# Chunked tail of the encoder step: last gate tile, final RMS norm and output stores

A Trainium2 kernel in raw Bass, reviewed for correctness before it was run.

## The reference

~~~python
import math, functools
import jax, jax.numpy as jnp
from jax import lax
import numpy as np
D_MODEL = 1024
BATCH = 1
SEQ = 1024
DEPTH = 1
DEC_BATCH = 1
DEC_SEQ = 32
PAST_LEN = 1024
CHUNK = 64
LEFT_CHUNKS = 8
BAND_PAST = LEFT_CHUNKS * CHUNK
BAND = BAND_PAST + CHUNK
D_ATTN = D_MODEL // 2
HEAD_DIM = 64
N_HEADS = D_ATTN // HEAD_DIM
REL_CLIP = 128
N_REL = 2 * REL_CLIP + 1
D_POOL = D_MODEL // 2
POOL_WINDOWS = (2, 4, 8, 16)
N_POOL_GRP = len(POOL_WINDOWS)
POOL_GRP = D_POOL // N_POOL_GRP
POOL_PAD = max(POOL_WINDOWS) - 1
N_BRANCH = 2
IN_COLS = D_POOL + 3 * D_ATTN + N_BRANCH * D_MODEL
D_FF = 2816
CONV_W = 3
PLE_DIM = 256
EPS = 1e-6
NEG_INF = -1e30
kernel_name = "hybrid_pool_chunkattn_streaming_encoder_step"
def rmsnorm(x, g):
    xf = x.astype(jnp.float32)
    y = xf * lax.rsqrt(jnp.mean(xf * xf, axis=-1, keepdims=True) + EPS)
    return (y * g.astype(jnp.float32)).astype(x.dtype)
def pool_mixer(u, buf, pos0, w_grp, scale):
    B, L, _ = u.shape
    full = jnp.concatenate([buf, u], axis=1)
    ff = full.astype(jnp.float32)
    cs = jnp.concatenate([jnp.zeros_like(ff[:, :1]), jnp.cumsum(ff, axis=1)], axis=1)
    pos = pos0 + jnp.arange(L, dtype=jnp.int32)
    means = []
    for g, w in enumerate(POOL_WINDOWS):
        sl = slice(g * POOL_GRP, (g + 1) * POOL_GRP)
        end = cs[:, POOL_PAD + 1:POOL_PAD + 1 + L, sl]
        start = cs[:, POOL_PAD + 1 - w:POOL_PAD + 1 - w + L, sl]
        cnt = jnp.minimum(pos + 1, w).astype(jnp.float32)[None, :, None]
        means.append((end - start) / cnt)
    d = (jnp.concatenate(means, axis=-1) - u.astype(jnp.float32)).astype(u.dtype)
    d = d.reshape(B, L, N_POOL_GRP, POOL_GRP)
    y = jnp.einsum('blgc,gcd->blgd', d, w_grp).reshape(B, L, D_POOL) * scale
    return y, full[:, -POOL_PAD:]
def band_attend(q, k, v, q_pos, k_pos, k_valid, rel_bias):
    s = jnp.einsum('bqhd,bkhd->bhqk', q, k).astype(jnp.float32) * (HEAD_DIM ** -0.5)
    rel = jnp.clip(q_pos[:, None] - k_pos[None, :], -REL_CLIP, REL_CLIP) + REL_CLIP
    s = s + rel_bias[:, rel].astype(jnp.float32)[None]
    s = jnp.where(k_valid[None, None, None, :], s, NEG_INF)
    p = jax.nn.softmax(s, axis=-1)
    return jnp.einsum('bhqk,bkhd->bqhd', p.astype(v.dtype), v)
def chunk_attention_prompt(q, k, v, rel_bias):
    B, L, H, Dh = q.shape
    n_chunks = L // CHUNK
    pad = jnp.zeros((B, BAND_PAST, H, Dh), k.dtype)
    k_pad = jnp.concatenate([pad, k], axis=1)
    v_pad = jnp.concatenate([pad, v], axis=1)
    def one_chunk(c):
        start = c * CHUNK
        q_c = lax.dynamic_slice_in_dim(q, start, CHUNK, axis=1)
        k_b = lax.dynamic_slice_in_dim(k_pad, start, BAND, axis=1)
        v_b = lax.dynamic_slice_in_dim(v_pad, start, BAND, axis=1)
        q_pos = start + jnp.arange(CHUNK, dtype=jnp.int32)
        k_pos = start - BAND_PAST + jnp.arange(BAND, dtype=jnp.int32)
        return band_attend(q_c, k_b, v_b, q_pos, k_pos, k_pos >= 0, rel_bias)
    out = lax.map(one_chunk, jnp.arange(n_chunks, dtype=jnp.int32))
    out = jnp.moveaxis(out, 0, 1).reshape(B, L, H * Dh)
    keep = min(BAND_PAST, L)
    return out, k[:, L - keep:], v[:, L - keep:]
def chunk_attention_sample(q, k, v, cache_k, cache_v, rel_bias):
    B, L, H, Dh = q.shape
    n_c = cache_k.shape[1]
    k_all = jnp.concatenate([cache_k, k], axis=1)
    v_all = jnp.concatenate([cache_v, v], axis=1)
    q_pos = PAST_LEN + jnp.arange(L, dtype=jnp.int32)
    k_pos = jnp.concatenate([PAST_LEN - n_c + jnp.arange(n_c, dtype=jnp.int32), q_pos])
    out = band_attend(q, k_all, v_all, q_pos, k_pos, k_pos >= 0, rel_bias).reshape(B, L, H * Dh)
    return out, k, v
def conv_ffn(h, buf, w_up, w_dw, b_dw, w_down):
    L = h.shape[1]
    up = h @ w_up
    a, b = jnp.split(up, 2, axis=-1)
    full = jnp.concatenate([buf, a], axis=1)
    conv = b_dw + sum(full[:, t:t + L] * w_dw[t] for t in range(CONV_W))
    y = (jax.nn.gelu(conv) * b) @ w_down
    return y, full[:, -(CONV_W - 1):]
def trunk_layer(x, p_i, pool_buf, conv_buf, pos0, attn_fn, lw):
    (g_mix, w_in, b_gate, w_pool_grp, pool_scale, w_pool_proj, w_attn_proj, w_out,
     g_ffn, w_up, w_dw, b_dw, w_down, g_ple, w_ple, w_ple_gate) = lw
    B, L, _ = x.shape
    h = rmsnorm(x, g_mix)
    z = h @ w_in
    u, q, k, v, gl = jnp.split(
        z, [D_POOL, D_POOL + D_ATTN, D_POOL + 2 * D_ATTN, D_POOL + 3 * D_ATTN], axis=-1)
    g_pool, g_attn = jnp.split(jax.nn.sigmoid(gl + b_gate), 2, axis=-1)
    pool_out, new_pool = pool_mixer(u, pool_buf, pos0, w_pool_grp, pool_scale)
    attn_out, new_k, new_v = attn_fn(q.reshape(B, L, N_HEADS, HEAD_DIM),
                                     k.reshape(B, L, N_HEADS, HEAD_DIM),
                                     v.reshape(B, L, N_HEADS, HEAD_DIM))
    merged = g_pool * (pool_out @ w_pool_proj) + g_attn * (attn_out @ w_attn_proj)
    x = x + merged @ w_out
    ffn_out, new_conv = conv_ffn(rmsnorm(x, g_ffn), conv_buf, w_up, w_dw, b_dw, w_down)
    x = x + ffn_out
    x = x + (p_i @ w_ple) * jax.nn.sigmoid(rmsnorm(x, g_ple) @ w_ple_gate)
    return x, new_pool, new_k, new_v, new_conv
def setup_inputs(seed: int = 0) -> dict:
    key = jax.random.key(seed)
    ks = jax.random.split(key, 32)
    def nrm(k, shape, scale=1.0):
        return jax.random.normal(k, shape, jnp.float32) * scale
    n_cache_att = min(BAND_PAST, PAST_LEN)
    return {
        "x_prompt": nrm(ks[0], (BATCH, SEQ, D_MODEL)),
        "x_sample": nrm(ks[1], (DEC_BATCH, DEC_SEQ, D_MODEL)),
        "cache_pool": nrm(ks[2], (DEPTH, DEC_BATCH, POOL_PAD, D_POOL)),
        "cache_k": nrm(ks[3], (DEPTH, DEC_BATCH, n_cache_att, N_HEADS, HEAD_DIM)),
        "cache_v": nrm(ks[4], (DEPTH, DEC_BATCH, n_cache_att, N_HEADS, HEAD_DIM)),
        "cache_ffn_conv": nrm(ks[5], (DEPTH, DEC_BATCH, CONV_W - 1, D_FF)),
        "p_prompt": nrm(ks[6], (DEPTH, BATCH, SEQ, PLE_DIM)),
        "p_sample": nrm(ks[7], (DEPTH, DEC_BATCH, DEC_SEQ, PLE_DIM)),
        "g_mix": 1.0 + nrm(ks[8], (DEPTH, D_MODEL), 0.02),
        "w_in": nrm(ks[9], (DEPTH, D_MODEL, IN_COLS), D_MODEL ** -0.5),
        "b_gate": nrm(ks[10], (DEPTH, N_BRANCH * D_MODEL), 0.02),
        "w_pool_grp": nrm(ks[11], (DEPTH, N_POOL_GRP, POOL_GRP, POOL_GRP), POOL_GRP ** -0.5),
        "pool_scale": 1.0 + nrm(ks[12], (DEPTH, D_POOL), 0.02),
        "rel_bias": nrm(ks[13], (DEPTH, N_HEADS, N_REL), 0.5),
        "w_pool_proj": nrm(ks[14], (DEPTH, D_POOL, D_MODEL), D_POOL ** -0.5),
        "w_attn_proj": nrm(ks[15], (DEPTH, D_ATTN, D_MODEL), D_ATTN ** -0.5),
        "w_out": nrm(ks[16], (DEPTH, D_MODEL, D_MODEL), D_MODEL ** -0.5),
        "g_ffn": 1.0 + nrm(ks[17], (DEPTH, D_MODEL), 0.02),
        "w_up": nrm(ks[18], (DEPTH, D_MODEL, 2 * D_FF), D_MODEL ** -0.5),
        "w_dw": nrm(ks[19], (DEPTH, CONV_W, D_FF), CONV_W ** -0.5),
        "b_dw": nrm(ks[20], (DEPTH, D_FF), 0.02),
        "w_down": nrm(ks[21], (DEPTH, D_FF, D_MODEL), D_FF ** -0.5),
        "g_ple": 1.0 + nrm(ks[22], (DEPTH, D_MODEL), 0.02),
        "w_ple": nrm(ks[23], (DEPTH, PLE_DIM, D_MODEL), PLE_DIM ** -0.5),
        "w_ple_gate": nrm(ks[24], (DEPTH, D_MODEL, D_MODEL), D_MODEL ** -0.5),
        "g_final": 1.0 + nrm(ks[25], (D_MODEL,), 0.02),
    }
def reference(x_prompt, x_sample, cache_pool, cache_k, cache_v, cache_ffn_conv, p_prompt, p_sample,
              g_mix, w_in, b_gate, w_pool_grp, pool_scale, rel_bias, w_pool_proj, w_attn_proj, w_out,
              g_ffn, w_up, w_dw, b_dw, w_down, g_ple, w_ple, w_ple_gate, g_final):
    xp, xs = x_prompt, x_sample
    B = xp.shape[0]
    pool_p, k_p, v_p, conv_p = [], [], [], []
    pool_s, k_s, v_s, conv_s = [], [], [], []
    for i in range(DEPTH):
        lw = (g_mix[i], w_in[i], b_gate[i], w_pool_grp[i], pool_scale[i], w_pool_proj[i],
              w_attn_proj[i], w_out[i], g_ffn[i], w_up[i], w_dw[i], b_dw[i], w_down[i],
              g_ple[i], w_ple[i], w_ple_gate[i])
        xp, a1, a2, a3, a4 = trunk_layer(
            xp, p_prompt[i],
            jnp.zeros((B, POOL_PAD, D_POOL), xp.dtype),
            jnp.zeros((B, CONV_W - 1, D_FF), xp.dtype),
            0,
            functools.partial(chunk_attention_prompt, rel_bias=rel_bias[i]),
            lw)
        pool_p.append(a1); k_p.append(a2); v_p.append(a3); conv_p.append(a4)
        xs, b1, b2, b3, b4 = trunk_layer(
            xs, p_sample[i], cache_pool[i], cache_ffn_conv[i], PAST_LEN,
            functools.partial(chunk_attention_sample, cache_k=cache_k[i], cache_v=cache_v[i],
                              rel_bias=rel_bias[i]),
            lw)
        pool_s.append(b1); k_s.append(b2); v_s.append(b3); conv_s.append(b4)
    y_prompt = rmsnorm(xp, g_final)
    y_sample = rmsnorm(xs, g_final)
    new_pool_prompt = jnp.stack(pool_p)
    new_k_prompt = jnp.stack(k_p)
    new_v_prompt = jnp.stack(v_p)
    new_conv_prompt = jnp.stack(conv_p)
    new_pool_sample = jnp.stack(pool_s)
    new_k_sample = jnp.stack(k_s)
    new_v_sample = jnp.stack(v_s)
    new_conv_sample = jnp.stack(conv_s)
    return (y_prompt, y_sample, new_pool_prompt, new_k_prompt, new_v_prompt, new_conv_prompt,
            new_pool_sample, new_k_sample, new_v_sample, new_conv_sample)
_drawn_inputs = setup_inputs
def setup_inputs(seed=0):
    import zlib
    import numpy as np
    out = dict(_drawn_inputs(seed))
    spreads = {}
    factors = {'g_mix': 2.901,
     'b_gate': 8.0,
     'pool_scale': 6.29,
     'g_ffn': 7.713,
     'b_dw': 16.109,
     'g_ple': 200.0,
     'g_final': 21.464,
     'cache_k': 6.64,
     'cache_v': 5.557,
     'p_prompt': 3.446,
     'p_sample': 3.397,
     'w_ple': 3.37,
     'w_ple_gate': 4.854}
    for name, (base, spread) in spreads.items():
        noise = np.random.default_rng([zlib.crc32(name.encode()), seed]).standard_normal(out[name].shape)
        drawn = base * np.exp(spread * noise) if base else spread * noise
        out[name] = __import__('jax').numpy.asarray(drawn.astype(out[name].dtype))
    for name, factor in factors.items():
        out[name] = (out[name] * factor).astype(out[name].dtype)
    return out
~~~

## The kernel before

This version passed the check below.

Parts that the change does not touch are left out, as marked.

~~~python
from contextlib import ExitStack
import numpy as np
import concourse.bass as bass
from concourse import mybir
ALU = mybir.AluOpType
ACT = mybir.ActivationFunctionType
F32 = mybir.dt.float32
F32R = mybir.dt.float32r
P = 128
D_MODEL = 1024
SEQ = 1024
NEW = 32
T = SEQ + NEW
CH = 3
CW = T // CH
KT = D_MODEL // P
HEAD = 64
PAIRS = D_MODEL // 2 // P
CHUNK = 64
PAST = 512
BAND = PAST + P
QT = SEQ // P
REL_CLIP = 128
N_REL = 2 * REL_CLIP + 1
LINE = PAST + P + REL_CLIP
WINDOWS = (2, 4, 8, 16)
PAD = 16
HIST = max(WINDOWS) - 1
UW = PAD + SEQ + PAD + NEW
SAMPLE_U = PAD + SEQ + PAD
FF = 2816
FT = FF // P
GROUPS = FT // 2
AW = 2 + SEQ + 2 + NEW
SAMPLE_A = 2 + SEQ + 2
CWID = AW - 2
PLE = 256
EPS = 1e-6
SCALE = HEAD ** -0.5
MASKED = -1e30
BIG = 3.0e38
S_PAIR = 0
S_GATE = 4 * PAIRS
S_OUT = S_GATE + 3 * KT
S_FFN = S_OUT + KT
S_PLE = S_FFN + 6 * GROUPS
S_PGATE = S_PLE + 2
TILES = S_PGATE + KT
J_FIRST = 1
J_POOL = J_FIRST + 2
J_GATE = J_POOL + PAIRS - 2
J_OUT = J_GATE + 4 * KT
J_FFN = J_OUT + KT
J_GROUP = J_FFN + 5
J_DOWN = J_GROUP + 12 * (GROUPS - 1)
J_PLE = J_DOWN + KT
J_NORM3 = J_PLE + KT
J_PGATE = J_NORM3 + 1
J_NORM4 = J_PGATE + KT
TILE_UNITS = 2 * (QT + 1)
OTILES = QT + 1
UNITS = PAIRS * TILE_UNITS
OUTS = PAIRS * OTILES
CHUNKS = CH * S_GATE
FIRST_CHUNKS = 3 * CH
VT_PARTS = 3
VT_SLOTS = (7, 9, 11)
def blocks_of(t):
    return min(PAST // P + 1, t + 1)
def tile_at(s):
    if s >= S_GATE:
        return s
    if s >= 3 * PAIRS:
        return 4 * (s - 3 * PAIRS) + 3
    return 4 * (s // 3) + (2, 1, 0)[s % 3]
def bank_of(d):
    return d if d < 2 * CH else d % 2
def slot_turns():
    vt = {(0, a): a for a in range(VT_PARTS)}
    ot = {}
    n_turns = VT_PARTS
    for n in range(UNITS + 4):
        i = n % TILE_UNITS
        if n % 2 == 0 and n >= 4:
            ot[n // 2 - 2] = n_turns
            n_turns += 1
        if i in VT_SLOTS and n // TILE_UNITS + 1 < PAIRS:
            vt[n // TILE_UNITS + 1, VT_SLOTS.index(i)] = n_turns
            n_turns += 1
    return ot, vt, n_turns
TURN_OT, TURN_VT, TURNS = slot_turns()
def build(nc, xT, pT, w_stream, w_group, relr, g_cols, bias_cols, pool_cols, dw_cols, ckT, cv, cpoolT, cconvT,
          o_y, o_pool_p, o_pool_s, o_k, o_v, o_conv):
    ctx = ExitStack()
    with ctx:
        line_row = nc.dram_tensor("bias_line", (2 * PAIRS, LINE), F32, kind="Internal").ap()
        line_dram = nc.dram_tensor("bias_lines", (2 * PAIRS, P, LINE), F32, kind="Internal").ap()
        base = (nc.sbuf_base + 63) // 64 * 64
        TB = T * 4
        R0, RA, RB = base, base + 16 * TB, base + 24 * TB
        RU = RB + 16 * TB
        R_END = RU + PAIRS * UW * 4
# ... lines 103 to 113 left out
        R_ACC = cursor[0]
# ... lines 115 to 129 left out
        rinv = fixed("rinv", [4])
        inv_cnt = fixed("inv_cnt", [PAIRS, PAD])
        o_tok = fixed("o_tok", [P])
        assert cursor[0] <= nc.sbuf_usable_end
        h1_hi = at("h1_hi", [KT, T], F32R, R0)
        h1_lo = at("h1_lo", [KT, T], F32R, R0 + 8 * TB)
        m_hi = at("m_hi", [KT, T], F32R, R0)
        m_lo = at("m_lo", [KT, T], F32R, R0 + 8 * TB)
        mid_hi = at("mid_hi", [2, T], F32R, R0)
        mid_lo = at("mid_lo", [2, T], F32R, R0 + 2 * TB)
        FW = 4352
        a_row = at("a_row", [AW], F32, R0 + 4 * TB)
        conv = at("conv", [CWID], F32, R0 + 4 * TB + FW)
        gel = at("gel", [CWID], F32, R0 + 4 * TB + 2 * FW)
        b_row = at("b_row", [T], F32, R0 + 4 * TB + 3 * FW)
        mid = at("mid", [T], F32, R0 + 4 * TB + 3 * FW + TB)
        ple = at("ple", [KT, T], F32, R0)
        gate_sb = at("gate_sb", [T], F32, R0 + 8 * TB)
        p_raw = at("p_raw", [2, T], F32, R0 + 10 * TB)
        p_hi = at("p_hi", [2, T], F32R, R0 + 12 * TB)
        p_lo = at("p_lo", [2, T], F32R, R0 + 14 * TB)
        assert 4 * TB + 3 * FW + 2 * TB <= 10 * TB
        x_in = at("x_in", [KT, T], F32, RA)
        at_hi = at("at_hi", [PAIRS, T], F32R, RA)
        at_lo = at("at_lo", [PAIRS, T], F32R, RA + 4 * TB)
        x_res = at("x_res", [KT, T], F32, RA)
        PAIR_BYTES = 3 * TB + OTILES * P * 4 + 2 * BAND * 4 + 2 * PAST * 4
        qT, kT, vT, v_tok, bias_sb, ck_sb, cv_sb = [], [], [], [], [], [], []
        for k in range(2):
            b = RB + k * PAIR_BYTES
            qT.append(at(f"qT{k}", [T], F32, b))
            kT.append(at(f"kT{k}", [T], F32, b + TB))
            vT.append(at(f"vT{k}", [T], F32, b + 2 * TB))
            v_tok.append(at(f"v_tok{k}", [OTILES, P], F32, b + 3 * TB))
            b += 3 * TB + OTILES * P * 4
            bias_sb.append(at(f"bias_sb{k}", [2, BAND], F32, b))
            ck_sb.append(at(f"ck_sb{k}", [PAST], F32, b + 2 * BAND * 4))
# ... lines 167 to 185 left out
        wg_lo = at("wg_lo", [PAIRS * P], F32R, b + 2 * PAIRS * P * 4)
        assert b + 3 * PAIRS * P * 4 <= RU
        merged = at("merged", [KT, T], F32, RB + 8 * TB)
        h2_hi = at("h2_hi", [KT, T], F32R, RB)
        h2_lo = at("h2_lo", [KT, T], F32R, RB + 8 * TB)
        u_row = at("u_row", [PAIRS, UW], F32, RU)
        ps = ctx.enter_context(nc.psum_tensor("ps", [P, 8 * 512], F32))
        def job_set(n):
            return ps[:, (n % 2) * 1536:(n % 2) * 1536 + 1536].rearrange("p (c n) -> p c n", c=CH)[:, :, 0:CW]
        def by_chunk(ap):
            return ap.rearrange("p (c n) -> p c n", c=CH)
        def bank(n, width=512):
            return ps[:, n * 512:n * 512 + width]
        ps_turn = bank(2)
        ps_s = ps[:, 3 * 512:3 * 512 + BAND]
        ps_pt = ps[:, 5 * 512:5 * 512 + BAND]
        ps_o = bank(7, P)
        ps_norm = [bank(6, CW), bank(7, CW), bank(6, CW)]
        def sem(name):
            return ctx.enter_context(nc.semaphore(name))
        w_loaded = [sem("w_loaded0"), sem("w_loaded1")]
        w_hi_done = sem("w_hi_done")
        w_split = sem("w_split")
        tile_done = sem("tile_done")
        part_done = sem("part_done")
        norm_done = sem("norm_done")
        pool_done = sem("pool_done")
        evacuated = sem("evacuated")
        x_loaded = [sem(f"x_loaded{k}") for k in range(KT)]
        consts_loaded = sem("consts_loaded")
        consts_made = sem("consts_made")
        group_hi = sem("group_hi")
        group_split = sem("group_split")
        pair_loaded = [sem("pair_loaded0"), sem("pair_loaded1")]
        pool_hist_loaded = sem("pool_hist_loaded")
        hi_done = sem("hi_done")
        h_split = sem("h_split")
# ... lines 223 to 254 left out
        m_split = sem("m_split")
        x_again = [sem(f"x_again{k}") for k in range(KT)]
        conv0_done = sem("conv0_done")
        conv1_done = sem("conv1_done")
        conv_done = sem("conv_done")
        gelu_done = sem("gelu_done")
        mid_ready = sem("mid_ready")
        mid_hi_done = sem("mid_hi_done")
        mid_split = sem("mid_split")
        conv_kept = sem("conv_kept")
        p_loaded = sem("p_loaded")
        p_hi_done = sem("p_hi_done")
        p_split = sem("p_split")
        gated = sem("gated")
        x4_ready = sem("x4_ready")
        y_ready = sem("y_ready")
        pool_stored = sem("pool_stored")
        stored = sem("stored")
        block = ctx.enter_context(nc.Block())
        @block.sync
        def _(sp):
            def load_tile(s, k, first=False):
                if not first:
                    sp.wait_ge(w_split, s - 1)
                sp.dma_start(w_raw[k][:], w_stream[tile_at(s) if isinstance(s, int) else s]).then_inc(w_loaded[k], 16)
            def load_pair(j):
                if j >= 2:
                    sp.wait_ge(s_read, TILE_UNITS * (j - 1))
                    sp.wait_ge(pv_done, TILE_UNITS * (j - 1))
                sp.dma_start(ck_sb[j % 2][:], ckT[j]).then_inc(pair_loaded[j % 2], 16)
                sp.dma_start(cv_sb[j % 2][:], cv[j]).then_inc(pair_loaded[j % 2], 16)
                sp.dma_start(bias_sb[j % 2][:], bass.AP(line_dram.tensor, 2 * j * P * LINE + P - 1,
                                                           [[LINE - 1, P], [P * LINE, 2], [1, BAND]])).then_inc(pair_loaded[j % 2], 16)
            def store_kv(j):
                sp.wait_ge(chunk_read, 3 * CH * j + 2 * CH)
                sp.dma_start(o_v[j], vT[j % 2][:, SEQ - PAST:T]).then_inc(kv_stored, 16)
                sp.dma_start(o_k[j], kT[j % 2][:, SEQ - PAST:T]).then_inc(kv_stored, 16)
            sp.dma_start(g_sb[:], g_cols).then_inc(consts_loaded, 16)
            sp.dma_start(x_in[:, 0, :], xT[0]).then_inc(x_loaded[0], 16)
            load_tile(0, 0, first=True)
            load_tile(1, 1, first=True)
            sp.dma_start(line[0:2 * PAIRS, LINE - N_REL:LINE], relr).then_inc(line_loaded, 16)
            for k in range(1, KT):
                sp.dma_start(x_in[:, k, :], xT[k]).then_inc(x_loaded[k], 16)
            sp.wait_ge(line_made, 1)
            sp.dma_start(line_row, line[0:2 * PAIRS, :]).then_inc(line_stored, 16)
            load_tile(2, 0)
            load_tile(3, 1)
            sp.wait_ge(line_stored, 16)
            sp.dma_start(line_dram, line_row[:, None, :].broadcast_to([2 * PAIRS, P, LINE])).then_inc(line_spread, 16)
            for dst, src in ((gate_b[:], bias_cols), (pool_sc[:], pool_cols), (dw[:], dw_cols),
                             (conv_hist[:], cconvT)):
                sp.dma_start(dst, src).then_inc(consts_loaded, 16)
            for g in range(PAIRS):
                sp.dma_start(u_row[:, g, SAMPLE_U - HIST:SAMPLE_U], cpoolT[g]).then_inc(pool_hist_loaded, 16)
            sp.wait_ge(line_spread, 16)
            load_pair(0)
            load_tile(4, 0)
            for j in range(PAIRS):
                store_kv(j)
                if j + 1 < PAIRS:
                    load_pair(j + 1)
                for s in range(3 * j + 5, 3 * j + 8):
                    load_tile(s, s % 2)
            sp.wait_ge(s_read, UNITS)
            sp.wait_ge(pv_done, UNITS)
            sp.dma_start(wg_raw[:], w_group).then_inc(group_loaded, 16)
            load_tile(S_GATE + 1, 1)
            with sp.Fori(S_GATE // 2 + 1, TILES // 2) as i:
                load_tile(2 * i, 0)
                load_tile(2 * i + 1, 1)
        n_consts = 4 + sum(WINDOWS)
        @block.gpsimd
        def _(pool):
            def split(s, i, k, free, count):
                pool.wait_ge(w_loaded[k], 16 * i + 16)
                if free is not None:
                    pool.wait_ge(free, count)
                pool.tensor_tensor(w_hi[k][:], w_raw[k][:], zero[:].broadcast_to([P, KT * P]), ALU.add).then_inc(w_hi_done, 1)
                pool.wait_ge(w_hi_done, s + 1)
                pool.tensor_tensor(w_lo[k][:], w_raw[k][:], w_hi[k][:].bitcast(F32), ALU.subtract).then_inc(w_split, 1)
            pool.memset(ones[:], 1.0).then_inc(consts_made, 1)
            pool.memset(ident[:], 0.0).then_inc(consts_made, 1)
            pool.wait_ge(consts_made, 2)
            pool.affine_select(out=ident[:], in_=ident[:], compare_op=ALU.not_equal, fill=1.0, base=0,
                               pattern=[[-1, P]], channel_multiplier=1).then_inc(consts_made, 1)
            pool.memset(zero[:], 0.0).then_inc(consts_made, 1)
            for g, w in enumerate(WINDOWS):
                for c in range(w - 1):
                    pool.memset(inv_cnt[:, g, c:c + 1], 1.0 / (c + 1)).then_inc(consts_made, 1)
# ... lines 345 to 352 left out
        def _(pe):
            def three(out, w_h, w_l, x_h, x_l, first, last):
                for n, (w, x) in enumerate(((w_h, x_h), (w_h, x_l), (w_l, x_h))):
                    for c in range(CH):
# ... lines 357 to 359 left out
            def chunk_part(s, d, b0, b1):
# ... lines 361 to 369 left out
                return mm
            def product(job, k, x_h, x_l, x0=0, w0=0, n=KT, ready=None):
                if job[0] > J_FIRST:
                    pe.wait_ge(evacuated, job[1])
                for b in range(n):
                    if ready is not None:
# ... lines 376 to 379 left out
                return mm
            def tile_ready(s):
                pe.wait_ge(w_split, s + 1)
            def norm(n, evac, ready):
                pe.wait_ge(acc_done, ready)
                pe.wait_ge(evacuated, evac)
                out = job_set(n)
                for c in range(CH):
                    mm = pe.matmul(out[:, c, :], ones[:], acc[:, c * CW:(c + 1) * CW], start=True, stop=True)
                mm.then_inc(norm_done, 1)
            pe.wait_ge(consts_made, n_consts)
            tile_ready(0)
# ... lines 392 to 502 left out
            for n in range(2):
                tile_ready(S_GATE + n)
                product((J_FIRST + n, J_FIRST + n - 1), n, h1_hi, h1_lo).then_inc(tile_done, 1)
            pe.wait_ge(group_split, 1)
            for g in range(PAIRS):
                pe.wait_ge(evacuated, J_POOL + g - 1)
                pe.wait_ge(d_split, g + 1)
                three(job_set(J_POOL + g), wg_hi[:, g * P:(g + 1) * P], wg_lo[:, g * P:(g + 1) * P],
                      d_hi[g % 2][:], d_lo[g % 2][:], True, True).then_inc(pool_done, 1)
            def gates(j, odd, first=False):
                for n in range(2) if not first else ():
                    s = 3 * j + n + S_GATE
                    tile_ready(s)
                    product((J_GATE + n, J_GATE + n - 1 + 4 * j), (odd + n) % 2, h1_hi, h1_lo).then_inc(tile_done, 1)
                tile_ready(3 * j + 2 + S_GATE)
                product((J_GATE + 2, J_GATE + (2 if first else 1 + 4 * j)), odd % 2, y_hi, y_lo, n=PAIRS
                        ).then_inc(part_done, 1)
                product((J_GATE + 3, J_GATE + 2 + 4 * j), odd % 2, at_hi, at_lo, w0=PAIRS, n=PAIRS).then_inc(tile_done, 1)
            gates(0, 0, first=True)
            gates(1, 1)
# ... lines 523 to 525 left out
            tile_ready(S_OUT)
            product((J_OUT, J_OUT - 1), 0, m_hi, m_lo, ready=(m_split, 1)).then_inc(tile_done, 1)
            tile_ready(S_OUT + 1)
            product((J_OUT + 1, J_OUT), 1, m_hi, m_lo).then_inc(tile_done, 1)
            with pe.Fori(1, KT // 2) as i:
                for k in range(2):
                    tile_ready(2 * i + k + S_OUT)
                    product((J_OUT + k, 2 * i + k + J_OUT - 1), k, m_hi, m_lo).then_inc(tile_done, 1)
            def up(job, s, k, **kw):
                tile_ready(s)
                product(job, k, h2_hi, h2_lo, **kw).then_inc(tile_done, 1)
            def down(job, evac, s, splits):
                pe.wait_ge(mid_split, splits)
                for m in range(KT):
# ... lines 540 to 542 left out
                    product((job + m, evac + m), k, mid_hi, mid_lo, w0=2 * (m % 4), n=2
                            ).then_inc(tile_done if m % 4 == 3 else part_done, 1)
            up((J_FFN + 1, J_FFN), S_FFN, 0, ready=(h_split, KT + 1))
            norm(J_FFN, J_FFN - 1, 2 * (KT - 1))
            up((J_FFN + 2, J_FFN + 1), S_FFN + 1, 1)
            up((J_FFN + 3, J_FFN + 2), S_FFN + 2, 0)
            up((J_FFN + 4, J_FFN + 3), S_FFN + 3, 1)
            with pe.Fori(0, GROUPS - 1) as g:
                s, e = S_FFN + 4 + 6 * g, J_GROUP - 1 + 12 * g
                up((J_GROUP, e), s, 0)
                up((J_GROUP + 1, e + 1), s + 1, 1)
                down(J_GROUP + 2, e + 2, s + 2, 2 * g + 2)
                up((J_GROUP + 10, e + 10), s + 4, 0)
                up((J_GROUP + 11, e + 11), s + 5, 1)
            down(J_DOWN, J_DOWN - 1, S_PLE - 2, FT)
            pe.wait_ge(p_split, 2)
            for m in range(KT):
                if m % 4 == 0:
                    tile_ready(S_PLE + m // 4)
                product((J_PLE + m, J_PLE + m - 1), m // 4, p_hi, p_lo, w0=2 * (m % 4), n=2
                        ).then_inc(tile_done if m % 4 == 3 else part_done, 1)
            norm(J_NORM3, J_NORM3 - 1, 3 * (KT - 1))
            pe.wait_ge(h_split, 3 * KT)
            with pe.Fori(0, KT // 2) as i:
                for k in range(2):
                    tile_ready(2 * i + k + S_PGATE)
                    product((J_PGATE + k, 2 * i + k + J_PGATE - 1), k, h2_hi, h2_lo).then_inc(tile_done, 1)
            norm(J_NORM4, J_NORM4 - 1, 4 * (KT - 1))
        @block.scalar
        def _(act):
            def g_col(which, k):
                return g_sb[:, which * KT + k:which * KT + k + 1]
            def square(x, n):
                if n % KT == 0:
                    act.activation(acc[:], x, ACT.Square).then_inc(sq_done, 1)
                else:
                    if n % KT > 1:
                        act.wait_ge(acc_done, n // KT * (KT - 1) + n % KT - 1)
                    act.activation(tmp[:, 0:T], x, ACT.Square).then_inc(sq_done, 1)
            def root(n, job, evac):
                act.wait_ge(norm_done, n)
                act.wait_ge(evacuated, evac)
                act.activation(by_chunk(rms[:]), job_set(job), ACT.Sqrt, bias=eps[:], scale=1.0 / D_MODEL
                               ).then_inc(root_done, 1)
            act.wait_ge(consts_loaded, 16)
            for k in range(KT):
                act.wait_ge(x_loaded[k], 16)
                act.activation(h1_hi[:, k, :], x_in[:, k, :], ACT.Copy, scale=g_col(0, k)).then_inc(hi_done, 1)
                square(x_in[:, k, :], k)
            for c in range(CH):
# ... lines 593 to 595 left out
            def exponentials(n):
# ... lines 597 to 605 left out
                act.activation(p_sb[n % 2][0:m, 0:nk], s_sb[n % 2][0:m, 0:nk], ACT.Exp, bias=nmax[0:m, c:c + 1],
                               scale=-1.0, accum_out=rsum[0:m, c:c + 1]).then_inc(p_done, 1)
            def read_output(o):
                m = P if o % OTILES < QT else NEW
# ... lines 610 to 613 left out
                for h in range(2):
                    c = (2 * o + h) % 4
                    ins = act.activation(o_tok[0:m, h * HEAD:(h + 1) * HEAD], ps_o[0:m, h * HEAD:(h + 1) * HEAD],
                                         ACT.Copy, scale=rinv[0:m, c:c + 1])
                ins.then_inc(o_read, 1)
            def output_hi(o):
                j, t = o // OTILES, o % OTILES
                m = P if t < QT else NEW
                act.wait_ge(turn_done, TURN_OT[o] + 1)
                act.activation(at_hi[:, j, t * P:t * P + m], ps_turn[:, 0:m], ACT.Copy).then_inc(at_hi_done, 1)
            for n in range(UNITS + 4):
                if n >= 4 and n % 2 == 0:
# ... lines 626 to 633 left out
            act.wait_ge(group_loaded, 16)
            act.activation(wg_hi[:], wg_raw[:], ACT.Copy).then_inc(group_hi, 1)
            def difference_hi(g):
                act.wait_ge(d_ready, g + 1)
                if g > 1:
                    act.wait_ge(pool_done, g - 1)
                act.activation(d_hi[g % 2][:, 0:SEQ], u_row[:, g, PAD:PAD + SEQ], ACT.Copy)
                act.activation(d_hi[g % 2][:, SEQ:T], u_row[:, g, SAMPLE_U:UW], ACT.Copy).then_inc(d_hi_done, 1)
            def pooled_hi(g):
                act.wait_ge(pool_done, g + 1)
                act.activation(by_chunk(y_hi[:, g, :]), job_set(J_POOL + g), ACT.Copy, scale=pool_sc[:, g:g + 1]
                               ).then_inc(y_hi_done, 1)
            def sigmoids(j, evac):
                act.wait_ge(evacuated, evac)
                act.activation(tmp[:, 0:T], tmp[:, 0:T], ACT.Sigmoid, bias=gate_b[:, bass.ds(j, 1)]
                               ).then_inc(gate_out, 1)
                act.wait_ge(evacuated, evac + 1)
                act.activation(acc[:], acc[:], ACT.Sigmoid, bias=gate_b[:, bass.ds(j + KT, 1)]
                               ).then_inc(gate_out, 1)
# ... lines 653 to 659 left out
            with act.Fori(1, KT) as j:
                sigmoids(j, J_GATE + 1 + 4 * j)
            act.wait_ge(tile_done, S_OUT - S_GATE)
            act.wait_ge(merged_ready, KT)
            for k in range(KT):
                act.activation(m_hi[:, k, :], merged[:, k, :], ACT.Copy).then_inc(m_hi_done, 1)
            act.wait_ge(m_split, KT)
            for k in range(KT):
                act.dma_start(x_res[:, k, :], xT[k]).then_inc(x_again[k], 16)
            for k in range(KT):
                act.wait_ge(evacuated, J_OUT + k + 1)
                act.activation(h2_hi[:, k, :], x_res[:, k, :], ACT.Copy, scale=g_col(1, k)).then_inc(hi_done, 1)
                square(x_res[:, k, :], KT + k)
            act.wait_ge(tile_done, S_FFN - S_GATE)
            act.dma_start(p_raw[:], pT).then_inc(p_loaded, 16)
            root(4, J_FFN, J_FFN)
            def ffn_tile(f, slot, evac, downs):
                act.wait_ge(evacuated, evac)
                act.activation(conv[:], a_row[:, 0:CWID], ACT.Identity, bias=dw[:, bass.ds(f + 3 * FT, 1)],
                               scale=dw[:, bass.ds(f, 1)]).then_inc(conv0_done, 1)
                act.activation(conv_new[:, f, 0:2], a_row[:, SEQ:SEQ + 2], ACT.Copy)
                act.activation(conv_new[:, f, 2:4], a_row[:, AW - 2:AW], ACT.Copy).then_inc(conv_kept, 1)
                act.wait_ge(conv_done, f + 1)
                act.activation(gel[:], conv[:], ACT.Gelu_apprx_tanh).then_inc(gelu_done, 1)
                act.wait_ge(mid_ready, f + 1)
                if downs is not None:
                    act.wait_ge(tile_done, downs - S_GATE)
                act.activation(mid_hi[:, slot, :], mid[:], ACT.Copy).then_inc(mid_hi_done, 1)
            ffn_tile(0, 0, J_FFN + 2, None)
            ffn_tile(1, 1, J_FFN + 4, None)
            act.wait_ge(p_loaded, 16)
            for k in range(2):
                act.activation(p_hi[:, k, :], p_raw[:, k, :], ACT.Copy).then_inc(p_hi_done, 1)
            with act.Fori(1, GROUPS) as g:
                for slot in range(2):
                    ffn_tile(2 * g + slot, slot, 12 * g + J_GROUP - 11 + 10 * slot, 6 * g + S_FFN + 2)
            act.wait_ge(conv_kept, FT)
            act.dma_start(o_conv, conv_new[:]).then_inc(stored, 16)
            for k in range(KT):
                act.wait_ge(evacuated, J_DOWN + k + 1)
                act.activation(h2_hi[:, k, :], x_res[:, k, :], ACT.Copy, scale=g_col(2, k)).then_inc(hi_done, 1)
            for k in range(KT):
                square(x_res[:, k, :], 2 * KT + k)
            root(5, J_NORM3, J_NORM3)
            for k in range(KT):
                act.wait_ge(evacuated, J_PGATE + k + 1)
                act.activation(gate_sb[:], gate_sb[:], ACT.Sigmoid).then_inc(gate_out, 1)
                act.wait_ge(x4_ready, k + 1)
                square(x_res[:, k, :], 3 * KT + k)
            root(6, J_NORM4, J_NORM4)
            for k in range(KT):
                act.wait_ge(y_ready, k + 1)
                act.dma_start(o_y[k], x_res[:, k, :]).then_inc(stored, 16)
            act.wait_ge(kv_stored, 32 * PAIRS)
            act.wait_ge(pool_stored, 32)
            act.wait_ge(stored, 16 * (1 + KT))
        @block.vector
        def _(dve):
            def g_col(which, k):
                return g_sb[:, which * KT + k:which * KT + k + 1]
            def input_lo(dst_hi, dst_lo, x, which, k, n):
                dve.wait_ge(hi_done, n + 1)
                dve.scalar_tensor_tensor(out=dst_lo[:, k, :], in0=x[:, k, :], scalar=g_col(which, k),
                                         in1=dst_hi[:, k, :].bitcast(F32), op0=ALU.mult, op1=ALU.subtract
                                         ).then_inc(h_split, 1)
            def add_squares(n):
                if n % KT:
                    dve.wait_ge(sq_done, n + 1)
                    if n % KT > 1:
                        dve.wait_ge(acc_done, n // KT * (KT - 1) + n % KT - 1)
                    dve.tensor_tensor(acc[:], acc[:], tmp[:, 0:T], ALU.add).then_inc(acc_done, 1)
            def invert_rms(n, job):
                dve.wait_ge(root_done, n)
                dve.memset(gap[:], 0.0).then_inc(evacuated, 1)
                dve.reciprocal(rms[:], rms[:]).then_inc(rms_ready, 1)
                dve.wait_ge(rms_ready, n)
                dve.wait_ge(evacuated, job + 1)
            def scaled(dst, job):
                dve.tensor_tensor(by_chunk(dst), job_set(job), by_chunk(rms[:]), ALU.mult).then_inc(evacuated, 1)
            def scaled_row(row, start, sample, job):
                s = job_set(job)
# ... lines 741 to 744 left out
                dve.tensor_tensor(row[:, sample:sample + NEW], s[:, 2, rest:CW], rms[:, SEQ:T], ALU.mult
                                  ).then_inc(evacuated, 1)
            dve.memset(eps[:], EPS).then_inc(evacuated, 1)
            far = slice(0, LINE - N_REL)
            dve.memset(line[0:2 * PAIRS, far], 0.0).then_inc(link, 1)
            dve.wait_ge(line_loaded, 16)
            dve.wait_ge(link, 1)
            dve.tensor_scalar(line[0:2 * PAIRS, far], line[0:2 * PAIRS, far],
                              line[0:2 * PAIRS, LINE - N_REL:LINE - N_REL + 1], None, ALU.add).then_inc(line_made, 1)
            dve.wait_ge(consts_loaded, 16)
            for k in range(KT):
# ... lines 756 to 758 left out
            dve.memset(u_row[:, :, PAD + SEQ:PAD + SEQ + 1], 0.0).then_inc(link, 1)
            def chunk_out(dst, d, factor=None):
                cols = slice(d % CH * CW, (d % CH + 1) * CW)
                dve.wait_ge(chunk_done, d + 1)
                if factor is None:
                    dve.tensor_tensor(dst[:, cols], bank(bank_of(d), CW), rms[:, cols], ALU.mult).then_inc(chunk_read, 1)
                else:
                    dve.scalar_tensor_tensor(out=dst[:, cols], in0=bank(bank_of(d), CW), scalar=factor, in1=rms[:, cols],
                                             op0=ALU.mult, op1=ALU.mult).then_inc(chunk_read, 1)
            def pooled_in(g, d):
                c = d % CH
                dve.wait_ge(chunk_done, d + 1)
                out = bank(bank_of(d), CW)
                if c < CH - 1:
                    dve.tensor_tensor(u_row[:, g, PAD + c * CW:PAD + (c + 1) * CW], out, rms[:, c * CW:(c + 1) * CW],
                                      ALU.mult).then_inc(chunk_read, 1)
                else:
                    rest = SEQ - c * CW
# ... lines 777 to 779 left out
            for c in range(CH):
                dve.wait_ge(root_done, c + 1)
                cols = slice(c * CW, (c + 1) * CW)
                dve.reciprocal(rms[:, cols], rms[:, cols]).then_inc(rms_ready, 1)
                dve.wait_ge(rms_ready, c + 1)
                chunk_out(vT[0], c)
# ... lines 786 to 958 left out
            dve.wait_ge(consts_loaded, 16 * 5)
            def ffn_a(f, s, job, evac, first=False):
                dve.wait_ge(tile_done, s + 1 - S_GATE)
                if not first:
                    dve.wait_ge(conv_kept, f)
                    dve.wait_ge(conv_done, f)
                dve.tensor_copy(a_row[:, SEQ + 2:SEQ + 4], conv_hist[:, f, :])
                scaled_row(a_row, 2, SAMPLE_A, job)
                dve.wait_ge(evacuated, evac + 1)
                dve.wait_ge(conv0_done, f + 1)
                dve.scalar_tensor_tensor(out=conv[:], in0=a_row[:, 1:1 + CWID], scalar=dw[:, bass.ds(f + FT, 1)],
                                         in1=conv[:], op0=ALU.mult, op1=ALU.add).then_inc(conv1_done, 1)
                dve.wait_ge(conv1_done, f + 1)
                dve.scalar_tensor_tensor(out=conv[:], in0=a_row[:, 2:2 + CWID], scalar=dw[:, bass.ds(f + 2 * FT, 1)],
                                         in1=conv[:], op0=ALU.mult, op1=ALU.add).then_inc(conv_done, 1)
            def ffn_b(f, s, job, evac, first=False):
                dve.wait_ge(tile_done, s + 1 - S_GATE)
                scaled(b_row[:], job)
                dve.wait_ge(evacuated, evac + 1)
                dve.wait_ge(gelu_done, f + 1)
                if not first:
                    dve.wait_ge(mid_split, f)
                dve.tensor_tensor(mid[:, 0:SEQ], gel[:, 0:SEQ], b_row[:, 0:SEQ], ALU.mult)
                dve.tensor_tensor(mid[:, SEQ:T], gel[:, SEQ + 2:CWID], b_row[:, SEQ:T], ALU.mult).then_inc(mid_ready, 1)
            def ffn_lo(f, slot):
                dve.wait_ge(mid_ready, f + 1)
# ... lines 985 to 987 left out
            def down_ready(m, s, parts):
                if m % 4 == 3:
                    dve.wait_ge(tile_done, s + m // 4 + 1 - S_GATE)
                else:
                    dve.wait_ge(part_done, parts + 3 * (m // 4) + m % 4 + 1)
# ... lines 993 to 1002 left out
            with dve.Fori(1, GROUPS) as g:
# ... lines 1004 to 1008 left out
                for m in range(KT):
                    down_ready(m, s + 2, 6 * g + KT - 6)
                    add_to_residual(m, J_GROUP + 2 + m)
                dve.wait_ge(evacuated, e + 10)
                ffn_lo(f, 0)
                ffn_a(f + 1, s + 4, J_GROUP + 10, e + 10)
                ffn_b(f + 1, s + 5, J_GROUP + 11, e + 11)
                ffn_lo(f + 1, 1)
            dve.wait_ge(evacuated, J_DOWN)
            for k in range(KT):
                down_ready(k, S_PLE - 2, KT + 6 * (GROUPS - 1))
                add_to_residual(k, J_DOWN + k)
                if k > 0:
                    dve.wait_ge(evacuated, J_DOWN + k)
                    input_lo(h2_hi, h2_lo, x_res, 2, k - 1, 2 * KT + k - 1)
            dve.wait_ge(evacuated, J_DOWN + KT)
            input_lo(h2_hi, h2_lo, x_res, 2, KT - 1, 3 * KT - 1)
            for m in range(KT):
                down_ready(m, S_PLE, KT + 6 * GROUPS)
                dve.tensor_copy(by_chunk(ple[:, m, :]), job_set(J_PLE + m)).then_inc(evacuated, 1)
                add_squares(2 * KT + m)
            invert_rms(5, J_NORM3)
            for k in range(KT):
                dve.wait_ge(tile_done, S_PGATE + k + 1 - S_GATE)
                if k > 0:
                    dve.wait_ge(x4_ready, k)
                scaled(gate_sb[:], J_PGATE + k)
                dve.wait_ge(gate_out, 2 * KT + k + 1)
                dve.tensor_tensor(gate_sb[:], gate_sb[:], ple[:, k, :], ALU.mult).then_inc(gated, 1)
                dve.wait_ge(gated, k + 1)
                dve.tensor_tensor(x_res[:, k, :], x_res[:, k, :], gate_sb[:], ALU.add).then_inc(x4_ready, 1)
                add_squares(3 * KT + k)
            invert_rms(6, J_NORM4)
            dve.wait_ge(x4_ready, KT)
            for k in range(KT):
                dve.scalar_tensor_tensor(out=x_res[:, k, :], in0=x_res[:, k, :], scalar=g_col(3, k), in1=rms[:],
                                         op0=ALU.mult, op1=ALU.mult).then_inc(y_ready, 1)
def blocks(w):
    k, n = w.shape
    return w.reshape(k // P, P, n // P, P).transpose(2, 1, 0, 3)
def weight_stream(i):
    w_in = blocks(i["w_in"][0])
    u, q, k, v = (w_in[n * PAIRS:(n + 1) * PAIRS] for n in range(4))
    gates = w_in[4 * PAIRS:]
    out = []
    for j in range(PAIRS):
        out += [q[j], k[j], v[j], u[j]]
    proj = np.concatenate([blocks(i["w_pool_proj"][0]), blocks(i["w_attn_proj"][0])], axis=2)
    for j in range(KT):
        out += [gates[j], gates[KT + j], proj[j]]
    out += list(blocks(i["w_out"][0]))
    up = blocks(i["w_up"][0])
    down = blocks(i["w_down"][0])
    def two_deep(w, g):
        part = w[:, :, 2 * g:2 * g + 2, :]
# ... lines 1064 to 1075 left out
def kernel(**inputs):
# ... lines 1077 to 1107 left out
    aps = [nc.dram_tensor(n, a.shape, F32, kind="ExternalInput").ap() for n, a in ins.items()]
    aps += [nc.dram_tensor(n, s, F32, kind="ExternalOutput").ap() for n, s in outs.items()]
# ... lines 1110 to 1119 left out
~~~

## The change

The change shortens the serial tail after the last gate product. The last output tile is computed in three token chunks. Each chunk's sum of squares is taken with tokens on partitions, so the square root and reciprocal run on three columns instead of a full row, and the result is spread back over all partitions by a matmul with a diagonal matrix. The final gain is applied to the first seven tiles ahead of time on the scalar engine. Each chunk is stored in two halves from two queues as soon as it is scaled.

~~~diff
--- before.py
+++ after.py
@@ -55,9 +55,10 @@
 J_DOWN = J_GROUP + 12 * (GROUPS - 1)
 J_PLE = J_DOWN + KT
 J_NORM3 = J_PLE + KT
 J_PGATE = J_NORM3 + 1
-J_NORM4 = J_PGATE + KT
+J_LAST = J_PGATE + KT - 1
+LAST_CHUNKS = ((0, 384), (384, 768), (768, T))
 TILE_UNITS = 2 * (QT + 1)
 OTILES = QT + 1
 UNITS = PAIRS * TILE_UNITS
 OUTS = PAIRS * OTILES
@@ -66,8 +67,11 @@
 VT_PARTS = 3
 VT_SLOTS = (7, 9, 11)
 def blocks_of(t):
     return min(PAST // P + 1, t + 1)
+def last_blocks(c):
+    lo, hi = LAST_CHUNKS[c]
+    return [(min(t, T - P), t - min(t, T - P), min(P, hi - t), i) for i, t in enumerate(range(lo, hi, P))]
 def tile_at(s):
     if s >= S_GATE:
         return s
     if s >= 3 * PAIRS:
@@ -144,8 +148,11 @@
         b_row = at("b_row", [T], F32, R0 + 4 * TB + 3 * FW)
         mid = at("mid", [T], F32, R0 + 4 * TB + 3 * FW + TB)
         ple = at("ple", [KT, T], F32, R0)
         gate_sb = at("gate_sb", [T], F32, R0 + 8 * TB)
+        rt = at("rt", [CH * 3], F32, R0 + 9 * TB)
+        ri = at("ri", [CH * 3], F32, R0 + 9 * TB + 64)
+        diag = [at(f"diag{c}", [3 * P], F32, R0 + 9 * TB + 128 + c * 3 * P * 4) for c in range(2)]
         p_raw = at("p_raw", [2, T], F32, R0 + 10 * TB)
         p_hi = at("p_hi", [2, T], F32R, R0 + 12 * TB)
         p_lo = at("p_lo", [2, T], F32R, R0 + 14 * TB)
         assert 4 * TB + 3 * FW + 2 * TB <= 10 * TB
@@ -200,8 +207,12 @@
         ps_s = ps[:, 3 * 512:3 * 512 + BAND]
         ps_pt = ps[:, 5 * 512:5 * 512 + BAND]
         ps_o = bank(7, P)
         ps_norm = [bank(6, CW), bank(7, CW), bank(6, CW)]
+        last_set = J_LAST % 2 * 1536
+        other_set = (1 - J_LAST % 2) * 1536
+        ps_last = [ps[:, last_set + c * 512:last_set + c * 512 + hi - lo] for c, (lo, hi) in enumerate(LAST_CHUNKS)]
+        ps_sum = [bank(6), bank(7), ps[:, other_set:other_set + 512]]
         def sem(name):
             return ctx.enter_context(nc.semaphore(name))
         w_loaded = [sem("w_loaded0"), sem("w_loaded1")]
         w_hi_done = sem("w_hi_done")
@@ -269,8 +280,20 @@
         x4_ready = sem("x4_ready")
         y_ready = sem("y_ready")
         pool_stored = sem("pool_stored")
         stored = sem("stored")
+        last_done = sem("last_done")
+        last_gate = sem("last_gate")
+        last_open = sem("last_open")
+        last_gated = sem("last_gated")
+        last_x = sem("last_x")
+        last_square = sem("last_square")
+        scaled_x = sem("scaled_x")
+        sum_done = sem("sum_done")
+        last_root = sem("last_root")
+        last_inv = sem("last_inv")
+        diag_done = sem("diag_done")
+        spread_done = sem("spread_done")
         block = ctx.enter_context(nc.Block())
         @block.sync
         def _(sp):
             def load_tile(s, k, first=False):
@@ -322,8 +345,11 @@
             load_tile(S_GATE + 1, 1)
             with sp.Fori(S_GATE // 2 + 1, TILES // 2) as i:
                 load_tile(2 * i, 0)
                 load_tile(2 * i + 1, 1)
+            for c, (lo, hi) in enumerate(LAST_CHUNKS):
+                sp.wait_ge(y_ready, 2 * c + 1)
+                sp.dma_start(o_y[0:4, :, lo:hi].rearrange("k p t -> p k t"), x_res[:, 0:4, lo:hi]).then_inc(stored, 16)
         n_consts = 4 + sum(WINDOWS)
         @block.gpsimd
         def _(pool):
             def split(s, i, k, free, count):
@@ -562,13 +588,43 @@
                 product((J_PLE + m, J_PLE + m - 1), m // 4, p_hi, p_lo, w0=2 * (m % 4), n=2
                         ).then_inc(tile_done if m % 4 == 3 else part_done, 1)
             norm(J_NORM3, J_NORM3 - 1, 3 * (KT - 1))
             pe.wait_ge(h_split, 3 * KT)
-            with pe.Fori(0, KT // 2) as i:
-                for k in range(2):
-                    tile_ready(2 * i + k + S_PGATE)
-                    product((J_PGATE + k, 2 * i + k + J_PGATE - 1), k, h2_hi, h2_lo).then_inc(tile_done, 1)
-            norm(J_NORM4, J_NORM4 - 1, 4 * (KT - 1))
+            for k in range(KT - 1):
+                tile_ready(S_PGATE + k)
+                product((J_PGATE + k, J_PGATE + k - 1), k % 2, h2_hi, h2_lo).then_inc(tile_done, 1)
+            tile_ready(S_PGATE + KT - 1)
+            pe.wait_ge(evacuated, J_LAST - 1)
+            for c, (lo, hi) in enumerate(LAST_CHUNKS):
+                k = (KT - 1) % 2
+                for b in range(KT):
+                    col = slice(b * P, (b + 1) * P)
+                    x_h, x_l = h2_hi[:, b, lo:hi], h2_lo[:, b, lo:hi]
+                    pe.matmul(ps_last[c], w_hi[k][:, col], x_h, start=b == 0, stop=False)
+                    pe.matmul(ps_last[c], w_hi[k][:, col], x_l, start=False, stop=False)
+                    mm = pe.matmul(ps_last[c], w_lo[k][:, col], x_h, start=False, stop=b == KT - 1)
+                mm.then_inc(last_done, 1)
+            def sums(c):
+                pe.wait_ge(acc_done, 4 * (KT - 1) - 1)
+                pe.wait_ge(last_square, c + 1)
+                if c == 2:
+                    pe.wait_ge(evacuated, J_LAST)
+                for t, _, _, i in last_blocks(c):
+                    pe.matmul(ps_sum[c][:, i:i + 1], acc[:, t:t + P], ones[:, 0:1], start=True, stop=False)
+                    mm = pe.matmul(ps_sum[c][:, i:i + 1], tmp[:, t:t + P], ones[:, 0:1], start=False, stop=True)
+                mm.then_inc(sum_done, 1)
+            def spread(c):
+                pe.wait_ge(diag_done, c + 1)
+                for _, off, n, i in last_blocks(c):
+                    mm = pe.matmul(ps_sum[c][:, i * P:i * P + n], ones[:], diag[c % 2][:, i * P + off:i * P + off + n],
+                                   start=True, stop=True)
+                mm.then_inc(spread_done, 1)
+            sums(0)
+            spread(0)
+            sums(1)
+            sums(2)
+            spread(1)
+            spread(2)
         @block.scalar
         def _(act):
             def g_col(which, k):
                 return g_sb[:, which * KT + k:which * KT + k + 1]
@@ -700,20 +756,44 @@
                 act.activation(h2_hi[:, k, :], x_res[:, k, :], ACT.Copy, scale=g_col(2, k)).then_inc(hi_done, 1)
             for k in range(KT):
                 square(x_res[:, k, :], 2 * KT + k)
             root(5, J_NORM3, J_NORM3)
-            for k in range(KT):
+            for k in range(KT - 1):
                 act.wait_ge(evacuated, J_PGATE + k + 1)
                 act.activation(gate_sb[:], gate_sb[:], ACT.Sigmoid).then_inc(gate_out, 1)
                 act.wait_ge(x4_ready, k + 1)
                 square(x_res[:, k, :], 3 * KT + k)
-            root(6, J_NORM4, J_NORM4)
-            for k in range(KT):
-                act.wait_ge(y_ready, k + 1)
-                act.dma_start(o_y[k], x_res[:, k, :]).then_inc(stored, 16)
+                act.wait_ge(sq_done, 3 * KT + k + 1)
+                act.activation(x_res[:, k, :], x_res[:, k, :], ACT.Copy, scale=g_col(3, k)).then_inc(scaled_x, 1)
+            def last_sigmoid(c):
+                lo, hi = LAST_CHUNKS[c]
+                act.wait_ge(last_gate, c + 1)
+                act.activation(gate_sb[:, lo:hi], gate_sb[:, lo:hi], ACT.Sigmoid).then_inc(last_open, 1)
+            def last_squares(c):
+                lo, hi = LAST_CHUNKS[c]
+                act.wait_ge(last_x, c + 1)
+                if c == 0:
+                    act.wait_ge(acc_done, 4 * (KT - 1) - 1)
+                act.activation(tmp[:, lo:hi], x_res[:, KT - 1, lo:hi], ACT.Square).then_inc(last_square, 1)
+            def last_roots(c):
+                act.wait_ge(sum_done, c + 1)
+                act.activation(rt[:, 3 * c:3 * c + 3], ps_sum[c][:, 0:3], ACT.Sqrt, bias=eps[:], scale=1.0 / D_MODEL
+                               ).then_inc(last_root, 1)
+            last_sigmoid(0)
+            last_squares(0)
+            last_roots(0)
+            last_sigmoid(1)
+            last_squares(1)
+            last_sigmoid(2)
+            last_squares(2)
+            last_roots(1)
+            last_roots(2)
+            for c, (lo, hi) in enumerate(LAST_CHUNKS):
+                act.wait_ge(y_ready, 2 * c + 2)
+                act.dma_start(o_y[4:KT, :, lo:hi].rearrange("k p t -> p k t"), x_res[:, 4:KT, lo:hi]).then_inc(stored, 16)
             act.wait_ge(kv_stored, 32 * PAIRS)
             act.wait_ge(pool_stored, 32)
-            act.wait_ge(stored, 16 * (1 + KT))
+            act.wait_ge(stored, 16 * (1 + 2 * CH))
         @block.vector
         def _(dve):
             def g_col(which, k):
                 return g_sb[:, which * KT + k:which * KT + k + 1]
@@ -1027,9 +1107,9 @@
                 down_ready(m, S_PLE, KT + 6 * GROUPS)
                 dve.tensor_copy(by_chunk(ple[:, m, :]), job_set(J_PLE + m)).then_inc(evacuated, 1)
                 add_squares(2 * KT + m)
             invert_rms(5, J_NORM3)
-            for k in range(KT):
+            for k in range(KT - 1):
                 dve.wait_ge(tile_done, S_PGATE + k + 1 - S_GATE)
                 if k > 0:
                     dve.wait_ge(x4_ready, k)
                 scaled(gate_sb[:], J_PGATE + k)
@@ -1037,13 +1117,61 @@
                 dve.tensor_tensor(gate_sb[:], gate_sb[:], ple[:, k, :], ALU.mult).then_inc(gated, 1)
                 dve.wait_ge(gated, k + 1)
                 dve.tensor_tensor(x_res[:, k, :], x_res[:, k, :], gate_sb[:], ALU.add).then_inc(x4_ready, 1)
                 add_squares(3 * KT + k)
-            invert_rms(6, J_NORM4)
-            dve.wait_ge(x4_ready, KT)
-            for k in range(KT):
-                dve.scalar_tensor_tensor(out=x_res[:, k, :], in0=x_res[:, k, :], scalar=g_col(3, k), in1=rms[:],
-                                         op0=ALU.mult, op1=ALU.mult).then_inc(y_ready, 1)
+            def last_scaled(c):
+                lo, hi = LAST_CHUNKS[c]
+                dve.wait_ge(last_done, c + 1)
+                if c == 0:
+                    dve.wait_ge(x4_ready, KT - 1)
+                dve.tensor_tensor(gate_sb[:, lo:hi], ps_last[c], rms[:, lo:hi], ALU.mult).then_inc(last_gate, 1)
+            def last_add(c):
+                lo, hi = LAST_CHUNKS[c]
+                dve.wait_ge(last_open, c + 1)
+                dve.tensor_tensor(gate_sb[:, lo:hi], gate_sb[:, lo:hi], ple[:, KT - 1, lo:hi], ALU.mult).then_inc(last_gated, 1)
+                dve.wait_ge(last_gated, c + 1)
+                dve.tensor_tensor(x_res[:, KT - 1, lo:hi], x_res[:, KT - 1, lo:hi], gate_sb[:, lo:hi], ALU.add
+                                  ).then_inc(last_x, 1)
+            def last_invert(c):
+                dve.wait_ge(last_root, c + 1)
+                if c == 2:
+                    dve.wait_ge(spread_done, 1)
+                dve.reciprocal(ri[:, 3 * c:3 * c + 3], rt[:, 3 * c:3 * c + 3]).then_inc(last_inv, 1)
+                dve.wait_ge(last_inv, c + 1)
+                for i in range(3):
+                    ins = dve.tensor_scalar(diag[c % 2][:, i * P:(i + 1) * P], ident[:], ri[:, 3 * c + i:3 * c + i + 1], None,
+                                            ALU.mult)
+                ins.then_inc(diag_done, 1)
+            def output(c, half):
+                lo, hi = LAST_CHUNKS[c]
+                n = hi - lo
+                dve.wait_ge(spread_done, c + 1)
+                if half == 0:
+                    if c == 0:
+                        dve.wait_ge(scaled_x, KT - 1)
+                    dve.tensor_tensor(x_res[:, 0:4, lo:hi], x_res[:, 0:4, lo:hi],
+                                      ps_sum[c][:, None, 0:n].broadcast_to([P, 4, n]), ALU.mult).then_inc(y_ready, 1)
+                else:
+                    dve.wait_ge(last_square, c + 1)
+                    dve.tensor_tensor(x_res[:, 4:KT - 1, lo:hi], x_res[:, 4:KT - 1, lo:hi],
+                                      ps_sum[c][:, None, 0:n].broadcast_to([P, KT - 5, n]), ALU.mult)
+                    dve.scalar_tensor_tensor(out=x_res[:, KT - 1, lo:hi], in0=x_res[:, KT - 1, lo:hi], scalar=g_col(3, KT - 1),
+                                             in1=ps_sum[c][:, 0:n], op0=ALU.mult, op1=ALU.mult).then_inc(y_ready, 1)
+            last_scaled(0)
+            last_add(0)
+            last_scaled(1)
+            last_invert(0)
+            last_add(1)
+            output(0, 0)
+            last_scaled(2)
+            last_add(2)
+            output(0, 1)
+            last_invert(1)
+            last_invert(2)
+            output(1, 0)
+            output(1, 1)
+            output(2, 0)
+            output(2, 1)
 def blocks(w):
     k, n = w.shape
     return w.reshape(k // P, P, n // P, P).transpose(2, 1, 0, 3)
 def weight_stream(i):
~~~

## The check

The check is the build for the chip, then a run in the instruction-level simulator with its race detector on. The run must end, and the outputs must be finite and agree with the reference within bounds. The ways it can end:

A. it passes
B. a data race: two accesses to the same memory (SBUF, PSUM or DRAM) that nothing orders, a PSUM bank conflict among them
C. a semaphore race: a wait that different increments can meet, or an increment or clear that is not ordered with a wait and can change what the wait sees
D. deadlock or hang: instructions wait on each other for ever, whether the build finds the cycle, the simulator stops, or the run times out
E. NaN or inf turns up in an output or on the way
F. wrong values: finite, but they differ from the reference by more than the check allows
G. a read of memory that was never written or still holds another tile's data, or an access out of bounds
H. the build refuses the kernel: no space, an operand or instruction that the hardware rules do not allow, or a check of the builder such as low-precision accumulation
I. the chip stops the program with an error

## The review, before the run

Constants: T=1056, J_PGATE=187, J_LAST=194, S_PGATE=116. So `last_set` is 0 (banks 0 to 2) and `other_set` is 1536 (bank 3).

**Last product.** `pe.wait_ge(evacuated, J_LAST - 1)` is 193, reached once job 192, the previous user of set 0, is evacuated. Tile 123 sits in weight slot 1, matching `k = (KT - 1) % 2`. Chunks of 384, 384 and 288 columns each fit one bank, with one start and one stop per chunk. DVE reads bank c after `last_done` c+1 while PE writes the next bank.

**Dropped increments.** `tile_done` and `evacuated` each end earlier. Nothing shown waits past them: the splitter for tile 123 should need only tile 121, and ACT's highest wait is `J_PGATE + 6 + 1` = 194. `acc_done` ends at 21+6 = 27, matching `4 * (KT - 1) - 1`.

**PSUM in the norm.**
- Banks 6 and 7 were last used in attention, and `acc_done` orders that.
- Bank 3 belonged to job 193; `pe.wait_ge(evacuated, J_LAST)` covers it.
- `sums` closes each column's pair before the next start. The Trainium skill's PSUM page says a start clears a bank's bits, not its data, so earlier columns survive.
- `spread` overwrites columns 0 to 2 only after ACT's root (`last_root`), DVE's reciprocal and `diag_done`.
- `output` reads after `spread_done`, and PE does not write that bank again.

**Indices.** `last_blocks(2)` gives starts 768, 896 and 928 with offset 96 and n=32 for the last. `tmp[:, 928:1056]` lies wholly in chunk 2. Partitions 96 to 127 are tokens 1024 to 1055, landing in columns 256 to 287. All 128 rows of the three sum columns are written, so `rt` holds no stale values.

**SBUF.** `rt`, `ri` and both `diag` buffers end at 9·TB+3200, below 10·TB. They overlap the last 384 bytes of `mid`, whose last readers are ordered long before by the norm-3 handshakes. `diag[0]` is reused at c=2 behind `dve.wait_ge(spread_done, 1)`. `gate_sb` waits on `x4_ready` 7. `tmp` waits on `acc_done` 27 before ACT overwrites it.

**x_res.** ACT's in-place gain follows `x4_ready` and its own `sq_done`. DVE waits for `scaled_x` 7 before multiplying tiles 0 to 6. Tile 7 waits on `last_square`, which follows `last_x`, so DVE's own read after write is also covered. Tile 7 gets its gain exactly once, in `scalar_tensor_tensor`.

**Deadlock.** DVE's `last_invert(0)` needs root 0, which needs sum 0, square 0 and add 0, all earlier in their queues. ACT's `last_sigmoid(1)` needs `last_scaled(1)`, issued before `last_invert(0)`. `last_add(2)` needs sigmoid 2, which follows square 1 and `last_add(1)`. `last_roots(1)` follows square 2, and PE runs `sums(2)` before `spread(1)`. There is no cycle.

**Stores.** `y_ready` rises 1 to 6 in the order of halves; SP waits on 1, 3, 5 and ACT on 2, 4, 6. `stored` totals 16·(1+6) = 112, exactly the final wait, with no intermediate wait on it. The stores cover all eight tiles and all 1056 tokens.

**Operands and numerics.** Each DVE instruction has at most one PSUM tensor input. The one-column fp32 matmul and the zero-stride middle dimension over PSUM look legal. The formula is unchanged: square root with eps, reciprocal, then gain.

**Least trust.** The chunked accesses `x_res[:, 0:4, lo:hi]` and the matching `o_y` slices interleave in address though they share no byte. A detector using bounding ranges would report a race. The existing strided memset into `u_row` beside history loads suggests exact ranges. Second is `ident`, now read long after attention; its allocation is not shown, but it is built at the start and appears to be a fixed constant.

Chances: A 83%, B 5%, C 2%, D 2%, E 1%, F 3%, G 1%, H 3%, I 0%.

Forecast: A

## The result

The version passed the check. It also gave the right result on a Trainium2 chip.

## Why

The version passed the check and was right on the chip. No run with a part left out is shown, so what follows is read from the code, and every slip named is not run.

**The PSUM banks of the spread.** `ps_sum` gives each chunk its own bank: 6, 7 and 3. DVE runs `last_add(2)` before `output(0, 1)`. The latest of the waits in PE's `sums(2)` is the one for the third `last_square`, which follows `last_add(2)`. Nothing orders `sums(2)` after `output(0, 1)`, which still reads `ps_sum[0]`. Reusing bank 6 for chunk 2, as `ps_norm` does, would let a PE write meet that read. With separate banks the two cannot touch.

**Sums and spread in one bank.** PE writes sums into columns 0 to 2 and later overwrites them with the spread. The chain is `sum_done`, ACT's root with `last_root`, DVE's reciprocal with `last_inv`, then `diag_done`, on which `spread` waits. Within the sums, each column's pair is closed before the next `start=True`. By the Trainium skill's PSUM page a start clears written-bits and leaves data alone, so the earlier columns keep their values. Opening all three columns before adding the `tmp` halves would have made the first two second halves overwrite their sums.

**The short block.** For chunk 2, `last_blocks` yields starts 768, 896 and 928. The last has offset 96 and width 32, so tokens 1024 to 1055 sit on partitions 96 to 127 and land in columns 256 to 287. All 128 rows of the sum are written, so the diagonal is built from real values. An offset of 0 would have scaled those 32 tokens by the factors of tokens 928 to 959: finite and wrong.

**The early gain.** ACT scales `x_res` tiles 0 to 6 in place only after `act.wait_ge(sq_done, 3 * KT + k + 1)`, so the squares use unscaled data. The scale placed before the square would put the gain into the norm. Tile 7 is left out of the `KT - 1` loop and gets `g_col(3, KT - 1)` once, in `scalar_tensor_tensor`. DVE's `dve.wait_ge(scaled_x, KT - 1)` stands before the first `output` write to tiles 0 to 3, and covers tiles 4 to 6 by program order.

**Queue order.** In ACT's code `last_roots(1)` stands after `last_squares(2)`. In DVE's code `last_add(2)` stands before `last_invert(1)`. So the add that takes `last_x` to 3 is issued before DVE waits for the second root. With `last_invert(1)` moved above `last_add(2)`, DVE would wait for the second root, while ACT, ahead of it at `last_squares(2)`, waited for the third `last_x` behind that same DVE wait.

**Counts.** `acc_done` ends at 27, equal to `4 * (KT - 1) - 1`. `evacuated` reaches 194 after job 193, equal to `J_LAST`. `y_ready` runs 1 to 6. `stored` collects 16·7 = 112, equal to `16 * (1 + 2 * CH)`. The old total of 144 would never have been reached.

**Waits covered twice.** `pe.wait_ge(evacuated, J_LAST)` for bank 3 follows from `acc_done` 27, whose last add comes after the evacuation of job 193 in DVE's code. `dve.wait_ge(spread_done, 1)` before `diag[0]` is reused follows a wait on the same value in `output(0, 0)`.

**Not settled.** The calls of the weight splitter `split` and the allocation of `ident` are not printed. The pass shows that they served, not how. Nothing shows which waits are needed, nor whether the tail became faster.

## On a chip

This version did give the right result on a Trainium2 chip. One hazard on a chip is same-engine read-after-write on the Vector engine: the Trainium skill's page "VectorE: DVE Perf Modes" says the pipeline drain does not make it safe, and the new tail guards its dependent pairs with `last_gated` and `last_inv`, or with a wait on the ACT step that lies between the two. How close other unwaited accesses come to each other in time on a chip rests on nothing shown.

## The review in hindsight

The forecast of A was right. What decided it was following each new buffer from writer to reader with numbers: banks 6, 7 and 3 for `ps_sum`, the short block at 928 with offset 96, `acc_done` 27, `evacuated` 194 and `stored` 112.

Its main worry was that interleaved chunks of `x_res` might be reported as overlapping. The `u_row` memset beside the history loads was fair evidence against it, and the pass agrees.

Two steps were looser than they look. "`diag[0]` is reused at c=2 behind `dve.wait_ge(spread_done, 1)`" is true, but `output(0, 0)`, earlier in DVE's code, already waits for that value. In the deadlock paragraph, "PE runs `sums(2)` before `spread(1)`" does not decide the absence of a cycle. `spread(1)` needs only the second diagonal, which does not depend on `sums(2)`. One order that does matter is `last_add(2)` before `last_invert(1)` on DVE. The review also did not say why chunk 2 needs a bank of its own.

## What to carry to other kernels

When a tail is cut into chunks that overlap across engines, write each engine's queue as a list and check that every wait is met by something that does not itself, through any queue, depend on that wait. Give each chunk its own PSUM bank unless a wait orders the next chunk's write after the last read of the bank, and check that the bank's earlier users are ordered before the first write too. When the last trip is peeled out of a loop, recount every semaphore that loop raised, the final total included. Where a short block is shifted back to fill 128 rows, follow its offset through to the output columns.
